# Two-layer token mixer with attention, gated recurrence, convolution and feed-forward

A Trainium2 kernel in Tile, and a series of changes to it. Each change is traced through the code, then its result is given.

Weights arrive by DMA in `piece` blocks; ScalarE copies each block into an `F32R` high part, VectorE subtracts to get the low part, and TensorE adds three partial products per block into a PSUM tile. Generators held in `jobs` (head norms, softmax heads, the recurrence `hgrn`) advance at the `tick` at which they are due, so their instructions are written between the matmuls of `unit` and `rows`. The large working tiles and the PSUM tiles come from tags with fixed slot counts in `TAGS` and `BANKS`, and Tile derives the semaphores and slot waits from the reads and writes. In `hgrn` the off-diagonal scores of a head come from eight block levels, the diagonal comes from a column sum of `qk`, and the result is normalised with `rsqrt` and gated.

## The inputs

The reference program's inputs, by name, type and shape:

~~~text
x: float32 [1, 256, 2048]
mem: float32 [1, 256, 2048]
norm_gain: float32 [1, 2048]
mem_norm_gain: float32 [1, 2048]
w_in: float32 [1, 2048, 12300]
b_forget: float32 [1, 12]
q_gain_a: float32 [1, 64]
k_gain_a: float32 [1, 64]
sinks_a: float32 [1, 12]
q_gain_b: float32 [1, 64]
k_gain_b: float32 [1, 64]
q_gain_c: float32 [1, 128]
k_gain_c: float32 [1, 128]
w_mem_kv: float32 [1, 2048, 1024]
w_branch_a: float32 [1, 768, 2048]
w_branch_b: float32 [1, 768, 2048]
w_branch_c: float32 [1, 512, 2048]
w_out: float32 [1, 2048, 2048]
mem_2: float32 [1, 256, 2048]
w_in_2: float32 [1, 2048, 14336]
conv_mix_w_2: float32 [1, 3, 1024]
hg_lower_bounds_2: float32 [1, 1024]
hg_norm_w_2: float32 [1, 1024]
w_mem_kv_2: float32 [1, 2048, 2048]
w_branch_2: float32 [1, 3, 1024, 2048]
w_out_2: float32 [1, 2048, 2048]
norm_mix_pre_2: float32 [1, 2048]
norm_mix_post_2: float32 [1, 2048]
norm_mem_2: float32 [1, 2048]
norm_ffn_pre_2: float32 [1, 2048]
norm_ffn_post_2: float32 [1, 2048]
w_ffn_up_2: float32 [1, 2048, 11264]
conv_ffn_w_2: float32 [1, 3, 5632]
conv_ffn_b_2: float32 [1, 5632]
w_ffn_down_2: float32 [1, 5632, 2048]
~~~

## The kernel

This version passes the check below. Parts that the changes do not touch are left out, as marked.

~~~python
from contextlib import ExitStack, contextmanager
import concourse.bass as bass
import concourse.tile as tile
from concourse import mybir
from concourse._compat import with_exitstack
from concourse.masks import make_identity
F32 = mybir.dt.float32
F32R = mybir.dt.float32r
BF16 = mybir.dt.bfloat16
I8 = mybir.dt.int8
U8 = mybir.dt.uint8
AF = mybir.ActivationFunctionType
ALU = mybir.AluOpType
AX = mybir.AxisListType
P = 128
S = 256
D = 2048
NP = 8
KP = 4
UC = 256
EPS = 1e-6
NEG = -1e30
FFN = 5632
LN2_60 = 41.58883083359672
TWO_60 = float(2 ** 60)
class Kern:
    TAGS = {"h": 16, "m": 16, "ya": 8, "yb": 8, "ym": 8, "z": 8, "w": 5, "s": 3, "pt": 2, "e": 4}
    BANKS = {"u": 3, "m": 1, "a": 2, "b": 1, "o": 1}
    BOOST = 1500
    def __init__(self, ctx, tc):
        self.tc = tc
        self.nc = tc.nc
        pool = lambda name, **kw: ctx.enter_context(tc.tile_pool(name=name, bufs=1, **kw))
        self.cp = pool("const")
        self.wp = pool("weights")
        self.hp = pool("acts")
        self.pp = pool("psum", space=bass.MemoryType.PSUM)
        self.n = 0
        self.now = self.next = self.rowed = 0
        self.jobs = []
        self.exps = True
    def const(self, shape, dt=F32, name="c"):
        self.n += 1
        return self.cp.tile(shape, dt, name=f"{name}{self.n}", tag=f"{name}{self.n}")
    def t(self, tag, dt=F32, shape=None):
        self.n += 1
        return self.hp.tile(shape or [P, 2, S], dt, name=f"{tag}{self.n}", tag=tag,
                            bufs=self.TAGS[tag])
    def of(self, tag):
        return lambda dt=F32: self.t(tag, dt)
    def wide(self, tag):
        return self.t(tag, shape=[P, 2 * UC])
    def w(self):
        return self.t("w")
    def e(self, shape=None):
        return self.t("e", shape=shape or [P, S])
    def small(self, cols, name="sm", bufs=6, p=P):
        self.n += 1
        return self.hp.tile([p, cols], F32, name=f"{name}{self.n}", tag=name, bufs=bufs)
    def stat(self):
        return self.small(2, "st", 12)
    def ps(self, tag, shape=None):
        self.n += 1
        return self.pp.tile(shape or [P, 2, S], F32, name=f"{tag}{self.n}", tag=tag,
                            bufs=self.BANKS[tag])
    def first(self, boost=1):
        return self.tc.high_priority(offset=int(boost * self.BOOST))
    def exp_ln(self):
        self.tc.keep_in_program_order(
            self.nc.scalar.preload_act_table_set("natural_log_exp_and_others"))
    @contextmanager
    def in_order(self, engines):
        traced = self.nc.cur_bb.bb.instructions
        n = len(traced)
        yield
        for eng in engines:
            mine = [i for i in traced[n:] if i.engine == eng]
            for a, b in zip(mine, mine[1:]):
                self.tc.add_manual_dep(
                    b, a.name,
                    mybir.DependencyInfo(mybir.DependencyClass.NoSync, mybir.DependencyReason.DATA),
                    reason="in_order")
    def sigmoid(self, out, x):
        with self.first():
            self.nc.scalar.activation(out, x, AF.Sigmoid)
            if self.jobs or self.exps:
                self.exp_ln()
    def start(self, gen, delay=0):
        job = [self.now + delay, gen]
        self.jobs.append(job)
        if delay == 0:
            self.step(job)
        return job
    def queue(self, gen, gap=2):
        at = max(self.now + 1, self.next)
        self.next = at + gap
        return self.start(gen, at - self.now)
    def step(self, job):
        while True:
            try:
                wait = next(job[1])
            except StopIteration:
                self.jobs.remove(job)
                return
            if wait:
                job[0] = self.now + wait
                return
    def tick(self):
        self.now += 1
        for job in list(self.jobs):
            if job[0] <= self.now:
                self.step(job)
    def finish(self, jobs=None):
        while any(j in self.jobs for j in (list(self.jobs) if jobs is None else jobs)):
            self.tick()
    def piece(self, srcs, nk, cols):
        nc = self.nc
        self.n += 1
        raw, wh, wl = [
            self.wp.tile([P, KP * UC], dt, name=f"{tag}{self.n}", tag=tag, bufs=4)[:, :nk * cols]
            .rearrange("p (k c) -> p k c", k=nk)
            for tag, dt in (("raw", F32), ("wh", F32R), ("wl", F32R))]
        with self.first():
            for c0, src in srcs:
                n = src.shape[2]
                nc.sync.dma_start(out=raw[:, :, c0:c0 + n], in_=src)
            nc.scalar.copy(wh, raw)
            nc.vector.tensor_tensor(wl, raw, wh.bitcast(F32), op=ALU.subtract)
        return wh, wl
    def unit(self, W, kt, c0, acts, tok=False, perm=None, cols=UC, before=None,
# ... lines 131 to 134 left out
        for k0 in range(0, kt, KP):
            nk = min(KP, kt - k0)
            if perm is None:
                srcs = [(0, W[:, k0:k0 + nk, c0:c0 + cols])]
            else:
                srcs = [(d, W[:, k0:k0 + nk, s:s + n]) for d, s, n in perm]
            wh, wl = ready[k0 // KP] if ready else self.piece(srcs, nk, cols)
            step = nk if before is None else 2
            for j0 in range(0, nk, step):
                js = range(j0, min(nk, j0 + step))
                if before is not None:
                    while made < min(ahead((k0 + j0) // 2), kt // 2):
                        before(made)
                        made += 1
                order = [(m, j, part) for low in range(2) for m in range(2 if cols > P else 1)
                         for j in js for part in ((2,) if low else (0, 1))]
                for m, j, part in order:
                    kk = k0 + j
                    x = acts[kk // 2][part == 1][:, kk % 2, :]
                    w = wl if part == 2 else wh
                    if tok:
                        out, a, b = ps[:, m, :cols], x[:, m * P:(m + 1) * P], w[:, j, :]
                    else:
                        n = min(P, cols)
                        out, a, b = ps[:n, m, :], w[:, j, m * P:m * P + n], x
                    nc.tensor.matmul(out, lhsT=a, rhs=b, start=first,
                                     stop=kk == kt - 1 and (m, j, part) == order[-1],
                                     skip_group_check=True)
                    first = False
# ... lines 164 to 166 left out
    def rows(self, W, kt, c0, acts, done=None):
        banks = ("u", "u", "u", "a")
        ps = []
        for t in range(2):
            ps.append(self.ps(banks[self.rowed % 4], [P, 2 * UC]))
            self.rowed += 1
        held = []
        def products(t, k0, w):
            for low in range(2):
                for j in range(2):
                    hi, lo = acts[k0 // 2]
                    for x, part in ((hi, 1),) if low else ((hi, 0), (lo, 0)):
                        self.nc.tensor.matmul(
                            ps[t], lhsT=x[:, j, t * P:(t + 1) * P], rhs=w[part][:, j, :],
                            start=k0 + j + low == 0 and x is hi,
                            stop=k0 + 2 == kt and j + low == 2)
        for k0 in range(0, kt, 2):
            w = self.piece([(0, W[:, k0:k0 + 2, c0:c0 + 2 * UC])], 2, 2 * UC)
            if done is None or k0 + 8 < kt:
                for t in range(2):
                    products(t, k0, w)
            else:
                held.append((k0, w))
            if k0 + 2 < kt:
                self.tick()
        if done is not None:
            for t in range(2):
                for piece in held:
                    products(t, *piece)
                done(t, ps[t])
        return ps
    def split(self, src, alloc):
        hi, lo = alloc(F32R), alloc(F32R)
        with self.first():
            self.nc.scalar.copy(hi, src)
            self.nc.vector.tensor_tensor(lo, src, hi.bitcast(F32), op=ALU.subtract)
        return hi, lo
    def rsqrt(self, out, ms, t):
        self.nc.scalar.activation(out, ms, AF.Ln, bias=self.eps)
        self.nc.vector.tensor_scalar(t, ms, EPS, None, op0=ALU.add)
        self.rsqrt_end(out, t)
    def rsqrt_end(self, out, t):
        nc = self.nc
        nc.scalar.activation(out, out, AF.Exp, scale=-0.5)
        nc.vector.tensor_tensor(t, t, out, op=ALU.mult)
        nc.vector.scalar_tensor_tensor(t, t, -0.5, out, op0=ALU.mult, op1=ALU.mult)
        nc.vector.scalar_tensor_tensor(out, t, 1.5, out, op0=ALU.add, op1=ALU.mult)
    def rs_of(self, ss, boost=1):
        nc = self.nc
        n = ss.shape[1]
        with self.first(boost):
            ms, rs = self.stat()[:, :n], self.small(2, "rs", 6)[:, :n]
            nc.vector.tensor_reduce(ms, ss, axis=AX.X, op=ALU.add)
            nc.scalar.activation(rs, ms, AF.Ln, bias=self.eps, scale=1.0 / D)
            nc.vector.tensor_scalar(ms, ms, 1.0 / D, EPS, op0=ALU.mult, op1=ALU.add)
            self.rsqrt_end(rs, ms)
        return rs
    def square(self, ss, x, t, c):
        self.n += 1
        junk = self.hp.tile([P, 2 * UC], BF16, name=f"junk{self.n}", tag="junk", bufs=2)
        self.nc.scalar.activation(junk[:, :x.shape[1]], x, AF.Square,
                                  accum_out=ss[:, t, c:c + 1])
    def squares(self, ss, x, c):
        for t in range(2):
            self.square(ss, x[t], t, c)
    def sums(self, n):
        return self.small(2 * n, "ss", 3).rearrange("p (t c) -> p t c", t=2)
    def load_rows(self, src, alloc, eng):
        nat = []
        for c in range(NP):
            x = alloc()
            eng.dma_start(out=x, in_=src[:, :, c * UC:(c + 1) * UC])
            nat.append((x[:, 0, :], x[:, 1, :]))
        return nat
    def turned(self, x, c, gain, alloc, boost=1):
        nc = self.nc
        tp = self.ps("boaa"[c % 4])
        for t in range(2):
            for f in range(2):
                nc.tensor.transpose(tp[:, f, t * P:(t + 1) * P], x[t][:, f * P:(f + 1) * P],
                                    self.ident)
        hi, lo = alloc(F32R), alloc(F32R)
        with self.first(boost):
            gcs = [gain[:, 2 * c + f:2 * c + f + 1] for f in range(2)]
            for f in range(2):
                nc.scalar.mul(hi[:, f, :], tp[:, f, :], gcs[f])
            for f in range(2):
                nc.vector.scalar_tensor_tensor(lo[:, f, :], tp[:, f, :], gcs[f],
                                               hi[:, f, :].bitcast(F32), op0=ALU.mult,
                                               op1=ALU.subtract)
        return hi, lo
    def normed(self, nat, rs, gain, allocs, out):
        for c, x in enumerate(nat):
            for t in range(2):
                self.nc.vector.tensor_scalar(x[t], x[t], rs[:, t:t + 1], None, op0=ALU.mult)
            yield 1
            out.append(self.turned(x, c, gain, allocs[c % len(allocs)]))
    def spread(self, rs, RS):
        nc = self.nc
        ps = self.ps("m", [P, S])
        for t in range(2):
            dg = self.e([P, P])
            nc.vector.tensor_scalar(dg, self.ident, rs[:, t:t + 1], float(P), op0=ALU.mult,
                                    op1=ALU.mult)
            nc.tensor.matmul(ps[:, t * P:(t + 1) * P], lhsT=self.mean, rhs=dg, start=True,
                             stop=True)
        nc.vector.tensor_copy(RS, ps)
    def head_norm(self, ps, ones, gain, tag, tick=True):
        nc = self.nc
        out = self.t(tag)
        def job():
            with self.first():
                sq = self.w()
                hi, lo = self.t("w", F32R), self.t("w", F32R)
                nc.scalar.activation(sq, ps, AF.Square)
                nc.scalar.copy(hi, sq)
                nc.vector.tensor_tensor(lo, sq, hi.bitcast(F32), op=ALU.subtract)
            yield 2
            ms = self.ps("m")
            for i, part in enumerate((hi, lo)):
                nc.tensor.matmul(ms.rearrange("p a b -> p (a b)"), lhsT=ones,
                                 rhs=part.rearrange("p a b -> p (a b)"), start=i == 0, stop=i == 1)
            with self.first():
                self.rsqrt(out, ms, sq)
                nc.vector.scalar_tensor_tensor(out, ps, gain, out, op0=ALU.mult, op1=ALU.mult)
        self.start(job())
        if tick:
            self.tick()
        return out
    def gated(self, out_ps, sz, hi, lo):
        nc = self.nc
        y = self.e(list(sz.shape))
        nc.vector.tensor_tensor(y, out_ps, sz, op=ALU.mult)
        nc.scalar.copy(hi, y)
        nc.vector.tensor_tensor(lo, y, hi.bitcast(F32), op=ALU.subtract)
    def silu(self, ps, tag):
        nc = self.nc
        out = self.t(tag)
        with self.first():
            sg = self.w()
            self.sigmoid(sg, ps)
            nc.vector.tensor_tensor(out, ps, sg, op=ALU.mult)
        self.tick()
        return out
    def copied(self, ps, tag, scale=None):
        out = self.t(tag)
        with self.first():
            if scale is None:
                self.nc.scalar.copy(out, ps)
            elif isinstance(scale, float):
                self.nc.scalar.mul(out, ps, scale)
            else:
                for t in range(2):
                    self.nc.scalar.mul(out[:, t, :], ps[:, t, :], scale[:, t:t + 1])
        self.tick()
        return out
    def windowed_pt(self, s):
        nc = self.nc
        tp = self.ps("b", [P, 3 * P])
        for i in range(3):
            nc.tensor.transpose(tp[:, i * P:(i + 1) * P], s[:, i * P:(i + 1) * P], self.ident)
        pt = self.t("pt", shape=[P, 3 * P])
        nc.vector.tensor_copy(pt, tp)
        return pt
    def softmax(self, sc):
        nc = self.nc
        m = self.stat()
        nc.vector.tensor_reduce(m, sc, axis=AX.X, op=ALU.max, negate=True)
        p = self.t("s")
        den = self.stat()
        for t in range(2):
            nc.scalar.activation(p[:, t, :], sc[:, t, :], AF.Exp, bias=m[:, t:t + 1],
                                 accum_out=den[:, t:t + 1])
        r = self.stat()
        nc.vector.reciprocal(r, den)
        for t in range(2):
            nc.vector.tensor_scalar(p[:, t, :], p[:, t, :], r[:, t:t + 1], None, op0=ALU.mult)
        return p
    def full_pt(self, p):
        nc = self.nc
        tp = self.ps("b")
        for k in range(2):
            for t in range(2):
                nc.tensor.transpose(tp[:, k, t * P:(t + 1) * P], p[:, t, k * P:(k + 1) * P],
                                    self.ident)
        pt = self.t("pt")
        nc.vector.tensor_copy(pt, tp)
        return pt
@with_exitstack
def body(ctx, tc, ins, out, dbg=None):
    nc = tc.nc
    K = Kern(ctx, tc)
# ... lines 359 to 365 left out
    nc.scalar.preload_act_table_set("natural_log_exp_and_others")
    K.eps = K.const([P, 1], name="eps")
    nc.vector.memset(K.eps, EPS)
    K.ident = K.const([P, P], name="ident")
    with tc.high_priority():
        make_identity(nc, K.ident)
    def columns(parts, name, eng, bank="b", tag="e"):
        raw = K.t(tag, shape=[P, P])
        n = sum(src.shape[0] for src in parts)
        res = K.const([P, n], name=name)
        n = 0
        for src in parts:
            nr, w = src.shape
            for i in range(P // w):
                eng.dma_start(out=raw[n:n + nr, i * w:(i + 1) * w], in_=src)
            n += nr
        def turn():
            tp = K.ps(bank, [P, P])
            nc.tensor.transpose(tp[:, :n], raw[:n, :], K.ident[:n, :n])
            nc.vector.tensor_copy(res, tp[:, :n])
        return res, turn
    with tc.high_priority(offset=2 * K.BOOST):
        g_mem, turn = columns([rows(a["mem_norm_gain"])], "v0", nc.scalar, "m")
        turn()
    ones_h, ones_b = [K.const([P, P], F32R, name="ones") for _ in range(2)]
    K.mean = ones_h.bitcast(F32)
    t = K.e([P, P])
    nc.vector.memset(t, 1.0 / P)
    nc.vector.tensor_copy(ones_h, t)
    t = K.e([P, P])
    nc.vector.memset(t, 0.0)
    for i in range(2):
        nc.vector.memset(t[i * 64:(i + 1) * 64, i * 64:(i + 1) * 64], 1.0 / 64)
    nc.vector.tensor_copy(ones_b, t)
    w_in = kview(a["w_in"][0])
    wm = kview(a["w_mem_kv"][0])
    mem = []
    def load_mem():
        with K.first():
            c, x = len(mem), K.t("ya")
            nc.sync.dma_start(out=x, in_=tok(a["mem"])[:, :, c * UC:(c + 1) * UC])
            mem.append((x[:, 0, :], x[:, 1, :]))
    memh = []
    def turn_mem(c):
        while len(mem) < min(NP, c + 2):
            load_mem()
        memh.append(K.turned(mem[c], c, g_mem, K.of("m"), 2))
    def raw_keys(ps):
        t = K.t("z")
        with K.first():
            nc.scalar.copy(t, ps)
        return t
    ENG = mybir.EngineType
    load_mem()
    with K.in_order([ENG.Activation, ENG.DVE]):
        turn_mem(0)
        turn_mem(1)
        mk_ps = K.unit(wm, 16, 0, memh, before=turn_mem, ahead=lambda g: g + 4)
    mk = [raw_keys(mk_ps)]
    last = [i for i in nc.cur_bb.bb.instructions if i.engine == ENG.Activation][-1]
    xn = K.load_rows(tok(a["x"]), K.of("ym"), nc.sync)
    v1, turn_v1 = columns([rows(a["norm_gain"]), rows(a["norm_mix_pre_2"]), rows(a["norm_mem_2"]),
                  rows(a["norm_ffn_pre_2"]), rows(a["hg_lower_bounds_2"]), rows(a["hg_norm_w_2"]),
                  a["q_gain_a"], a["k_gain_a"], a["q_gain_b"], a["k_gain_b"], a["q_gain_c"],
                  a["k_gain_c"], rows3(a["conv_mix_w_2"])], "v1", nc.gpsimd)
    g_x, g_mix, g_mem2, g_ffn = [v1[:, 16 * i:16 * i + 16] for i in range(4)]
    lbT, hgw, hgain, conv_mix = v1[:, 64:72], v1[:, 72:80], v1[:, 80:86], v1[:, 86:110]
    hx = []
    rs_of = {}
    def first_norms():
# ... lines 436 to 456 left out
    K.finish()
    hg_q = K.const([P, 3], name="hgq")
    for i, f in enumerate((0.125, 0.125, float(P ** -0.5))):
        nc.vector.tensor_scalar(col(hg_q, i), col(hgain, 2 * i), f, None, op0=ALU.mult)
    sinks = K.const([P, 12], name="sink")
    nc.gpsimd.dma_start(out=sinks, in_=a["sinks_a"][0].partition_broadcast(P))
    bfor = K.const([12, 1], name="bfor")
    nc.gpsimd.dma_start(out=bfor, in_=a["b_forget"].rearrange("o h -> h o"))
    cw = a["conv_ffn_w_2"]
    v2, turn_v2 = columns([rows(cw[:, 0, :]), rows(cw[:, 1, :])], "v2", nc.gpsimd, tag="ya")
    v3, turn_v3 = columns([rows(cw[:, 2, :]), rows(a["conv_ffn_b_2"])], "v3", nc.gpsimd,
                          tag="ya")
    yh = {}
    def causal_probs(s, nm, dx):
        den = K.stat()
        for t, sl in ((0, slice(0, P)), (1, slice(P, 3 * P))):
            nc.scalar.activation(s[:, sl], s[:, sl], AF.Exp, bias=nm[:, t:t + 1],
                                 accum_out=den[:, t:t + 1])
        if dx is not None:
            e = K.stat()
            nc.scalar.activation(e, nm, AF.Exp, bias=dx)
            nc.vector.tensor_tensor(den, den, e, op=ALU.add)
        r = K.stat()
        nc.vector.reciprocal(r, den)
        for t, sl in ((0, slice(0, P)), (1, slice(P, 3 * P))):
            nc.vector.tensor_scalar(s[:, sl], s[:, sl], r[:, t:t + 1], None, op0=ALU.mult)
    def causal_pv(h, pt, pv, vpad):
        nc.tensor.matmul(pv, lhsT=vpad[:, 0, :], rhs=pt[:, :S], start=h % 2 == 0, stop=False,
                         skip_group_check=True)
        nc.tensor.matmul(pv[:, P:], lhsT=vpad[:, 1, :], rhs=pt[:, S:], start=False,
                         stop=h % 2 == 1, skip_group_check=True)
    def scores(sc, q, k):
        nc.tensor.matmul(sc[:, :P], lhsT=q[:, :P], rhs=k[:, :P], start=True, stop=True)
        nc.tensor.matmul(sc[:, P:], lhsT=q[:, P:], rhs=k, start=True, stop=True)
    def gate_y(pv, u, sz, name):
        if u % 2 == 0:
            yh.setdefault(name, []).append((K.t("y" + name, F32R), K.t("y" + name, F32R)))
        hi, lo = yh[name][-1]
        K.gated(pv, sz[u // 2][:, u % 2, :], hi[:, u % 2, :], lo[:, u % 2, :])
    vpads = []
    for i in range(2):
        t = K.t("yb", shape=[P, 2, 2, P])
        nc.gpsimd.memset(t, 0.0)
        vpads += [t[:, 0], t[:, 1]]
    def pad_v(h, src, c0):
        half = h % 2
        t = vpads[(h // 2 % 2) * 2 + half]
        nc.gpsimd.tensor_copy(t[:, :, half * 64:half * 64 + 64], src[:, :, c0:c0 + 64])
        return t
    OB = 2048
# ... lines 507 to 513 left out
    def neg_log1p_exp(out, x):
        nc.scalar.activation(out, x, AF.Exp, scale=-1.0)
        nc.scalar.activation(out, out, AF.Ln, bias=1.0)
# ... lines 517 to 528 left out
    def turn_cum():
        yield 4
        cT_ps = K.ps("b", [P, 2, 12])
        for t in range(2):
            nc.tensor.transpose(cT_ps[:, t, :], cum[:, t * P:(t + 1) * P], K.ident[:12, :12])
        nc.vector.tensor_copy(cT, cT_ps)
        yield 2
        turn_v2()
        yield 2
        turn_v3()
# ... lines 539 to 541 left out
    PROBS = 4
# ... lines 543 to 641 left out
    def query_a(c):
        perm = [(m * P + i * 64, tiles[2 * c + m][i] * 64, 64) for m in range(2) for i in range(2)]
        qa.append(K.head_norm(K.unit(w_in, 16, 0, hx, perm=perm), ones_b, col(hg_q, 0), "m"))
    def gate_a(c):
        za.append(K.silu(K.unit(w_in, 16, 1280 + c * UC, hx), "z"))
# ... lines 647 to 667 left out
        def gate(i, c):
            W, c0 = gates[i]
            g = K.unit(W, 16, c0 + c * UC, hx)
            sg = K.w()
            K.sigmoid(sg, g)
            K.tick()
            return sg
# ... lines 675 to 712 left out
    for c in range(NP // 2):
# ... lines 714 to 722 left out
        for t in range(2):
            nc.gpsimd.dma_start(out=x1[:, t, cs], in_=y[t])
        K.squares(ss, y, c)
        nat += halves(y)
# ... lines 727 to 734 left out
    K.finish([x_job])
    lb = K.const([P, 8], name="lb")
    t0 = K.const([P, 8], name="lbt")
    nc.vector.tensor_tensor(t0, lbT, lbT, op=ALU.subtract)
    nc.scalar.activation(t0, t0, AF.Exp)
    nc.vector.reciprocal(lb, t0)
    nc.vector.tensor_tensor(t0, t0, lb, op=ALU.mult)
    nc.vector.tensor_tensor(lb, t0, t0, op=ALU.subtract)
    nc.vector.tensor_scalar(lb, lb, 0.0, 1.0, op0=ALU.max, op1=ALU.min)
    oml = K.const([P, 8], name="oml")
    nc.vector.tensor_scalar(oml, lb, -1.0, 1.0, op0=ALU.mult, op1=ALU.add)
    llb = K.const([P, 8], name="llb")
    nc.vector.tensor_scalar(llb, lb, 1e-30, None, op0=ALU.add)
    nc.scalar.activation(llb, llb, AF.Ln, scale=TWO_60)
    nc.vector.tensor_scalar(llb, llb, LN2_60, None, op0=ALU.subtract)
    l1m = K.const([P, 8], name="l1m")
    nc.vector.tensor_scalar(l1m, oml, 2.0 ** -63, None, op0=ALU.max)
    nc.scalar.activation(l1m, l1m, AF.Ln)
    levels = (128, 64, 32, 16, 8, 4, 2, 1)
    masks = {}
    mt = K.e([P, P])
    for L in levels[1:]:
        m8 = K.const([P, P // 2], I8, name="mask")
        nc.gpsimd.memset(mt, 1.0)
        v = mt.rearrange("p (b l) -> p b l", l=2 * L)
        nb = P // (2 * L)
        nc.gpsimd.affine_select(out=v, in_=v, pattern=[[-2 * L, nb], [0, 2 * L]],
                                compare_op=ALU.is_ge, fill=0.0, base=0, channel_multiplier=1)
        nc.gpsimd.affine_select(out=v, in_=v, pattern=[[2 * L, nb], [0, 2 * L]],
                                compare_op=ALU.is_gt, fill=0.0, base=L, channel_multiplier=-1)
        nc.gpsimd.tensor_copy(m8.rearrange("p (b l) -> p b l", l=L), v[:, :, L:])
        masks[L] = m8.bitcast(U8)
    diagonal = K.ident.bitcast(mybir.dt.int32)
    reset = K.t("m")
    nc.gpsimd.memset(reset, 1.0)
    nc.gpsimd.memset(reset.rearrange("p a (c l) -> p (a c) l", l=64)[:, :, 0:1], 0.0)
    st = [K.t("m", shape=[P, 3 * P]) for _ in range(2)]
    for t in st:
        nc.gpsimd.memset(t, 0.0)
    qks = [K.t("m") for _ in range(3)]
    for t in qks:
        nc.gpsimd.memset(t, 0.0)
    yb2 = []
    OF, OQ, OV, OG = 4096, 3072, 5120, 6144
    def forget(f_ps, c):
# ... lines 780 to 782 left out
        neg_log1p_exp(az, az)
        nc.vector.scalar_tensor_tensor(ls, f_ps, 0.0, az, op0=ALU.min, op1=ALU.subtract)
        nc.vector.tensor_tensor(kk, ls, f_ps, op=ALU.subtract)
        nc.scalar.activation(kk, kk, AF.Exp)
        for j in range(2):
            h = 2 * c + j
            nc.vector.tensor_scalar(kk[:, j, :], kk[:, j, :], col(oml, h), 1e-30, op0=ALU.mult,
                                    op1=ALU.subtract)
            nc.vector.tensor_scalar(ls[:, j, :], ls[:, j, :], col(l1m, h), None, op0=ALU.add)
            nc.vector.tensor_scalar(lf[:, j, :], ls[:, j, :], col(llb, h), None, op0=ALU.max)
            nc.vector.scalar_tensor_tensor(ls[:, j, :], ls[:, j, :], col(llb, h), lf[:, j, :],
                                           op0=ALU.min, op1=ALU.subtract)
        nc.scalar.activation(ls, ls, AF.Exp)
        nc.scalar.activation(ls, ls, AF.Ln, bias=1.0)
        nc.vector.tensor_tensor(lf, lf, ls, op=ALU.add)
        flat = lambda t: t.rearrange("p a s -> p (a s)")
        nc.vector.tensor_tensor_scan(flat(b), flat(reset), flat(lf), 0.0, op0=ALU.mult, op1=ALU.add)
        return kk, b
    def hgrn(c, b, q, kk, v, sgate, hi, lo):
        for j in range(2):
            h = 2 * c + j
            bj, qj, kj = b[:, j, :], q[:, j, :], kk[:, j, :]
            stt = st[j]
            sd = stt.rearrange("p (a b) -> p a b", a=3)
            diag = sd[:, 0::2, :]
            qk = K.t("pt", shape=[P, S])
            nc.vector.scalar_tensor_tensor(qk, qj, float(P), kj, op0=ALU.mult, op1=ALU.mult)
            ends = K.small(4, "ends", 2)
            nc.vector.tensor_copy(ends, bj[:, 63::64])
            def scaled(i):
                L = levels[i]
                nd = K.t("s", shape=[P, S])
                if L == 128:
                    nc.vector.tensor_scalar(nd[:, 0:64], bj[:, 0:64], ends[:, 0:1], -1.0,
                                            op0=ALU.subtract, op1=ALU.mult)
                    nc.vector.tensor_scalar(nd[:, 0:64], nd[:, 0:64], ends[:, 1:2], None,
                                            op0=ALU.add)
                    nc.vector.tensor_scalar(nd[:, 64:128], bj[:, 64:128], ends[:, 1:2], -1.0,
                                            op0=ALU.subtract, op1=ALU.mult)
                    nc.vector.tensor_copy(nd[:, 128:192], bj[:, 128:192])
                    nc.vector.tensor_scalar(nd[:, 192:256], bj[:, 192:256], ends[:, 2:3], None,
                                            op0=ALU.add)
                else:
                    nb = S // (2 * L)
                    bv = bj.rearrange("p (b e l) -> p b e l", b=nb, e=2)
                    nv = nd.rearrange("p (b e l) -> p b e l", b=nb, e=2)
                    mid = bv[:, :, 0, L - 1:L].broadcast_to([P, nb, L])
                    nc.gpsimd.tensor_tensor(nv[:, :, 0, :], mid, bv[:, :, 0, :], op=ALU.subtract)
                    if L == 64:
                        nc.vector.tensor_copy(nv[:, :, 1, :], bv[:, :, 1, :])
                    else:
                        nc.vector.tensor_tensor(nv[:, :, 1, :], bv[:, :, 1, :], mid,
                                                op=ALU.subtract)
                nc.scalar.activation(nd, nd, AF.Exp)
                qs, ks = qks[i % 3][:, 0, :], qks[i % 3][:, 1, :]
                half = lambda t, e: t.rearrange("p (b e l) -> p b e l", e=2, l=L)[:, :, e, :]
                nc.vector.tensor_tensor(qs[:, :P].rearrange("p (b l) -> p b l", l=L),
                                        half(qj, 1), half(nd, 1), op=ALU.mult)
                nc.gpsimd.tensor_tensor(half(ks, 0), half(kj, 0), half(nd, 0), op=ALU.mult)
            def level(i):
                L = levels[i]
                qs, ks = qks[i % 3][:, 0, :], qks[i % 3][:, 1, :]
                if L == 128:
                    sp = K.ps("a", [P, P])
                    nc.tensor.matmul(sp, lhsT=ks[:, :P], rhs=qs[:, :P], start=True, stop=True)
                    nc.scalar.copy(sd[:, 1, :], sp)
                    return
                nb = P // (2 * L)
                sp = K.ps("a", [P, 2, P // 2])
                for t in range(2):
                    nc.tensor.matmul(sp[:, t, :], lhsT=ks[:, t * P:(t + 1) * P],
                                     rhs=qs[:, t * 64:(t + 1) * 64], start=True, stop=True)
                right = diag.rearrange("p t (b e l) -> p t b e l", e=2, l=L)[:, :, :, 1, :]
                mask = masks[L].rearrange("p (b l) -> p b l", l=L)
                nc.vector.copy_predicated(right, mask.unsqueeze(1).broadcast_to([P, 2, nb, L]),
                                          sp.rearrange("p t (b l) -> p t b l", l=L))
            scaled(0)
            yield 1
            dp = K.ps("a", [P, 2, P])
            nc.tensor.matmul(dp.rearrange("p a b -> p (a b)"), lhsT=K.mean, rhs=qk, start=True,
                             stop=True)
            nc.vector.copy_predicated(diag, diagonal.unsqueeze(1).broadcast_to([P, 2, P]), dp)
            scaled(1)
            yield 1
            for i in range(len(levels)):
                level(i)
                if i + 2 < len(levels):
                    scaled(i + 2)
                yield 1
            o = K.ps("o", [P, S])
            vs = slice(j * P, (j + 1) * P)
            nc.tensor.matmul(o, lhsT=v[:, 0, vs], rhs=stt[:, :S], start=True, stop=False,
                             skip_group_check=True)
            nc.tensor.matmul(o[:, P:], lhsT=v[:, 1, vs], rhs=stt[:, S:], start=False, stop=True,
                             skip_group_check=True)
            sq = K.e()
            nc.scalar.activation(sq, o, AF.Square)
            yield 1
            ms = K.ps("m", [P, S])
            nc.tensor.matmul(ms, lhsT=K.mean, rhs=sq, start=True, stop=True)
            K.rsqrt(sq, ms, K.t("w", shape=[P, S]))
            nc.vector.scalar_tensor_tensor(sq, o, col(hgw, h), sq, op0=ALU.mult, op1=ALU.mult)
            K.gated(sq, sgate[:, j, :], hi[:, j, :], lo[:, j, :])
    def hgrn_pair(c):
        f_ps = K.unit(w2, 16, OF + c * UC, hx)
        with K.first():
            kk, b = forget(f_ps, c)
        K.tick()
        q_ps = K.unit(w2, 16, OQ + c * UC, hx)
        with K.first():
            sg, q = K.w(), K.t("z")
            K.sigmoid(sg, q_ps)
            nc.vector.scalar_tensor_tensor(q, q_ps, float(P ** -0.5), sg, op0=ALU.mult,
                                           op1=ALU.mult)
        K.tick()
        v = K.copied(K.unit(w2, 16, OV + c * UC, hx, tok=True), "z")
        sgate = K.silu(K.unit(w2, 16, OG + c * UC, hx), "m")
        hi, lo = K.t("yb", F32R), K.t("yb", F32R)
        yb2.append((hi, lo))
        last = max([j[0] for j in hg_jobs if j in K.jobs] + [K.now]) - K.now
        hg_jobs.append(K.start(chain(hgrn(c, b, q, kk, v, sgate, hi, lo)), last + 1))
    hg_jobs = []
    running = []
    def chain(gen):
        running.append(gen)
        while running[0] is not gen:
            yield 1
        yield from gen
        running.pop(0)
    def conv3(src, dst, taps, bias):
        if bias is None:
            nc.scalar.mul(dst, src, taps[2])
        else:
            nc.scalar.activation(dst, src, AF.Identity, scale=taps[2], bias=bias)
        for d, w in ((1, taps[1]), (2, taps[0])):
            nc.vector.scalar_tensor_tensor(dst[:, d:], src[:, :S - d], w, dst[:, d:],
                                           op0=ALU.mult, op1=ALU.add)
    ya2 = []
    def conv_pair(c):
        cc = K.unit(w2, 16, 1024 + c * UC, hx)
        u, y = K.w(), K.w()
        with K.first():
            nc.scalar.copy(u, cc)
        K.tick()
        cv = K.unit(w2, 16, 2048 + c * UC, hx)
# ... lines 928 to 939 left out
    def head_m(h, q):
        sc = K.ps("a")
        for t in range(2):
            for k in range(2):
                nc.tensor.matmul(sc[:, t, :], lhsT=q[:, k, t * P:(t + 1) * P], rhs=mk2[h][:, k, :],
                                 start=k == 0, stop=k == 1)
        p = K.softmax(sc)
# ... lines 947 to 950 left out
        for d in range(2):
            for k in range(2):
                nc.tensor.matmul(o[:, d, :], lhsT=mv2[h][:, k, d * P:(d + 1) * P], rhs=pt[:, k, :],
                                 start=k == 0, stop=k == 1)
        ym2.append(K.split(o, K.of("ym")))
# ... lines 956 to 970 left out
    def post_gain(src, cs):
        t = K.wide("s")
        nc.gpsimd.dma_start(out=t, in_=src[0, cs].partition_broadcast(P))
        return t
# ... lines 975 to 1000 left out
    def add(c):
        with K.first():
            for t in range(2):
                nc.vector.scalar_tensor_tensor(mix[c][t], mix[c][t], rs[:, t:t + 1], x1r[c][t],
                                               op0=ALU.mult, op1=ALU.add)
        for t in range(2):
            nc.gpsimd.dma_start(out=x2[:, t, c * UC:(c + 1) * UC], in_=mix[c][t])
    def residual(c):
        if c + 1 < NP:
            add(c + 1)
        if c == 2:
            ready.append(up_piece(12))
        hx.append(K.turned(mix[c], c, g_ffn, K.of("h")))
        if c > 1:
            K.squares(ss, mix[c - 2], c - 2)
    RS = K.small(S, "RS", 1)
# ... lines 1017 to 1050 left out
    def finish(t, ps):
        with K.first():
            K.square(ss, ps, t, NP // 2 - 1)
            rs = K.rs_of(ss[:, t:t + 1, :])
            nc.vector.tensor_tensor(fo[-1][t], ps, gr, op=ALU.mult)
        for c in range(NP // 2):
            nc.vector.scalar_tensor_tensor(fo[c][t], fo[c][t], rs, xr[c][t], op0=ALU.mult,
                                           op1=ALU.add)
            nc.sync.dma_start(out=tok(out)[:, t, 2 * c * UC:2 * (c + 1) * UC], in_=fo[c][t])
# ... lines 1060 to 1073 left out
_INS = ["x", "mem", "norm_gain", "mem_norm_gain", "w_in", "b_forget", "q_gain_a", "k_gain_a",
# ... lines 1075 to 1079 left out
def kernel(**inputs):
# ... lines 1081 to 1085 left out
    for name in _INS:
        arr = _np.ascontiguousarray(inputs[name])
        arrays[f"in_{name}"] = arr
        args[name] = nc.dram_tensor(f"in_{name}", arr.shape, F32, kind="ExternalInput").ap()
    out = nc.dram_tensor("out_0", (1, S, D), F32, kind="ExternalOutput").ap()
# ... lines 1091 to 1095 left out
~~~

## The check

Each version is built for the chip and then run in the instruction-level simulator with its race detector on. The run must end, and the outputs must be finite and agree with the reference within bounds. A version can fail by a data race (a PSUM bank conflict among them), a semaphore race, a deadlock, NaN or inf, wrong values, a read of memory that it has not written, or a refusal by the build. The simulator fills memory that was never written with NaN and refuses most reads of bytes that still belong to an earlier tile. Tile gives a tile its slot at its first write; tiles of one tag take their slots in the order in which the code first writes them, while other ready work may be reordered; a deadlock over slots is found when the kernel is built.

## Change 1, to the kernel above

~~~diff
--- before.py
+++ after.py
@@ -806,7 +806,7 @@
             sd = stt.rearrange("p (a b) -> p a b", a=3)
             diag = sd[:, 0::2, :]
             qk = K.t("pt", shape=[P, S])
-            nc.vector.scalar_tensor_tensor(qk, qj, float(P), kj, op0=ALU.mult, op1=ALU.mult)
+            nc.vector.tensor_tensor(qk, qj, kj, op=ALU.mult)
             ends = K.small(4, "ends", 2)
             nc.vector.tensor_copy(ends, bj[:, 63::64])
             def scaled(i):
~~~

The change forms `qk` as the plain product of `qj` and `kj`, dropping the `float(P)` factor that `scalar_tensor_tensor` applied. Two things are to be checked: whether `qk` is still fully written in its `pt` slot before the `dp` matmul reads it, and whether the `dp` matmul with `K.mean` as `lhsT` still gives the column sums of `qj * kj` at the scale `diag` needs.

`qj` and `kj` are the `[P, S]` slices `q[:, j, :]` and `kk[:, j, :]`. The new `nc.vector.tensor_tensor(qk, qj, kj, op=ALU.mult)` writes all 256 columns on all 128 partitions of `qk`. The only reader is the `dp` matmul with `rhs=qk`, and Tile makes it wait for that write and keeps the `pt` slot until it has read. The first place holds.

`K.mean` is `ones_h.bitcast(F32)`, and `ones_h` is copied from a tile set to `1.0 / P`, so every entry is 1/128. The Trainium skill's TensorE page gives a matmul as `lhsT.T @ rhs`, so each row of `dp` is the column sum of `qk` divided by 128. With `qk` a plain product, nothing multiplies the 128 back.

`copy_predicated(diag, ...)` puts these values on the diagonal. The off-diagonal entries come from `sp`, whose matmuls of `ks` and `qs` carry no 1/128. The diagonal is therefore 128 times too small against its neighbours, and the later `rsqrt`, which rescales a whole column of `o`, cannot restore the ratio. The recurrence output is wrong.

Verdict: it gives wrong values.

Result: the version gave wrong values.

~~~text
output 0 (1, 256, 2048): relative error 4.928e-01 (under 2e-2 is asked for); farthest at (0, 134, 456): -19.118192672729492 for 485.142822265625
~~~

## Change 2, to the kernel above

~~~diff
--- before.py
+++ after.py
@@ -201,8 +201,9 @@
             self.nc.scalar.copy(hi, src)
             self.nc.vector.tensor_tensor(lo, src, hi.bitcast(F32), op=ALU.subtract)
         return hi, lo
-    def rsqrt(self, out, ms, t):
-        self.nc.scalar.activation(out, ms, AF.Ln, bias=self.eps)
+    def rsqrt(self, out, ms):
+        t = self.stat() if out.shape[-1] <= 4 else self.t("w", shape=list(out.shape))
+        self.nc.scalar.activation(out, ms, AF.Ln, bias=self.eps[:out.shape[0]])
         self.nc.vector.tensor_scalar(t, ms, EPS, None, op0=ALU.add)
         self.rsqrt_end(out, t)
     def rsqrt_end(self, out, t):
@@ -266,9 +267,8 @@
         ps = self.ps("m", [P, S])
         for t in range(2):
             dg = self.e([P, P])
-            nc.vector.tensor_scalar(dg, self.ident, rs[:, t:t + 1], float(P), op0=ALU.mult,
-                                    op1=ALU.mult)
-            nc.tensor.matmul(ps[:, t * P:(t + 1) * P], lhsT=self.mean, rhs=dg, start=True,
+            nc.vector.tensor_scalar(dg, self.ident, rs[:, t:t + 1], None, op0=ALU.mult)
+            nc.tensor.matmul(ps[:, t * P:(t + 1) * P], lhsT=self.ones, rhs=dg, start=True,
                              stop=True)
         nc.vector.tensor_copy(RS, ps)
     def head_norm(self, ps, ones, gain, tag, tick=True):
@@ -277,18 +277,15 @@
         def job():
             with self.first():
                 sq = self.w()
-                hi, lo = self.t("w", F32R), self.t("w", F32R)
                 nc.scalar.activation(sq, ps, AF.Square)
-                nc.scalar.copy(hi, sq)
-                nc.vector.tensor_tensor(lo, sq, hi.bitcast(F32), op=ALU.subtract)
             yield 2
             ms = self.ps("m")
-            for i, part in enumerate((hi, lo)):
-                nc.tensor.matmul(ms.rearrange("p a b -> p (a b)"), lhsT=ones,
-                                 rhs=part.rearrange("p a b -> p (a b)"), start=i == 0, stop=i == 1)
+            nc.tensor.matmul(ms.rearrange("p a b -> p (a b)"), lhsT=ones,
+                             rhs=sq.rearrange("p a b -> p (a b)"), start=True, stop=True)
             with self.first():
-                self.rsqrt(out, ms, sq)
-                nc.vector.scalar_tensor_tensor(out, ps, gain, out, op0=ALU.mult, op1=ALU.mult)
+                r = self.w()
+                self.rsqrt(r, ms)
+                nc.vector.scalar_tensor_tensor(out, ps, gain, r, op0=ALU.mult, op1=ALU.mult)
         self.start(job())
         if tick:
             self.tick()
@@ -387,16 +384,14 @@
     with tc.high_priority(offset=2 * K.BOOST):
         g_mem, turn = columns([rows(a["mem_norm_gain"])], "v0", nc.scalar, "m")
         turn()
-    ones_h, ones_b = [K.const([P, P], F32R, name="ones") for _ in range(2)]
-    K.mean = ones_h.bitcast(F32)
-    t = K.e([P, P])
-    nc.vector.memset(t, 1.0 / P)
-    nc.vector.tensor_copy(ones_h, t)
-    t = K.e([P, P])
-    nc.vector.memset(t, 0.0)
+    ones = K.ones = K.const([P, P], name="ones")
+    nc.vector.memset(ones, 1.0)
+    ones_h = K.const([P, P], name="onesh")
+    nc.vector.memset(ones_h, 1.0 / P)
+    ones_b = K.const([P, P], name="onesb")
+    nc.vector.memset(ones_b, 0.0)
     for i in range(2):
-        nc.vector.memset(t[i * 64:(i + 1) * 64, i * 64:(i + 1) * 64], 1.0 / 64)
-    nc.vector.tensor_copy(ones_b, t)
+        nc.vector.memset(ones_b[i * 64:(i + 1) * 64, i * 64:(i + 1) * 64], 1.0 / 64)
     w_in = kview(a["w_in"][0])
     wm = kview(a["w_mem_kv"][0])
     mem = []
@@ -411,7 +406,7 @@
             load_mem()
         memh.append(K.turned(mem[c], c, g_mem, K.of("m"), 2))
     def raw_keys(ps):
-        t = K.t("z")
+        t = K.w()
         with K.first():
             nc.scalar.copy(t, ps)
         return t
@@ -859,7 +854,7 @@
             scaled(0)
             yield 1
             dp = K.ps("a", [P, 2, P])
-            nc.tensor.matmul(dp.rearrange("p a b -> p (a b)"), lhsT=K.mean, rhs=qk, start=True,
+            nc.tensor.matmul(dp.rearrange("p a b -> p (a b)"), lhsT=ones, rhs=qk, start=True,
                              stop=True)
             nc.vector.copy_predicated(diag, diagonal.unsqueeze(1).broadcast_to([P, 2, P]), dp)
             scaled(1)
@@ -879,8 +874,8 @@
             nc.scalar.activation(sq, o, AF.Square)
             yield 1
             ms = K.ps("m", [P, S])
-            nc.tensor.matmul(ms, lhsT=K.mean, rhs=sq, start=True, stop=True)
-            K.rsqrt(sq, ms, K.t("w", shape=[P, S]))
+            nc.tensor.matmul(ms, lhsT=ones_h, rhs=sq, start=True, stop=True)
+            K.rsqrt(sq, ms)
             nc.vector.scalar_tensor_tensor(sq, o, col(hgw, h), sq, op0=ALU.mult, op1=ALU.mult)
             K.gated(sq, sgate[:, j, :], hi[:, j, :], lo[:, j, :])
     def hgrn_pair(c):
~~~

The change replaces the split `F32R` averaging by plain fp32 matmuls with `ones`, `ones_h` and `ones_b`, gives `rsqrt` its own scratch, and puts the `raw_keys` copy in `w`. Two things are to be checked: whether the scale in `qk` and the entries of `dp`'s `lhsT` multiply to one, and whether the five `w` slots serve `raw_keys`, `head_norm` and `rsqrt` without a cycle of waits.

`qk` is still formed by `scalar_tensor_tensor(qk, qj, float(P), kj, ...)`, so it holds 128 times `qj * kj`. The `dp` matmul now takes `lhsT=ones`, and `nc.vector.memset(ones, 1.0)` fills that matrix. The column sum is multiplied by 128 · 1 = 128. In `spread` both sides moved together: `dg` lost its `float(P)` and its `lhsT` became `self.ones`, product one. At `dp` only the matrix moved.

In `head_norm`, `sq` is last read by the `ms` matmul, and `r` is first written by an `Ln` that reads `ms`; `t` is last read inside `rsqrt_end`. The `raw_keys` tile holds the same copy under another tag. A cycle of waits over `w` slots would stop the build, not alter a number.

So the first place decides. `copy_predicated(diag, ...)` stores diagonal scores 128 times too large, while the entries from `sp` keep weight one. Normalising `o` by its own mean square scales both alike and leaves the ratio wrong, so the gated values are wrong.

Verdict: it gives wrong values.

Result: the version gave wrong values.

~~~text
output 0 (1, 256, 2048): relative error 2.802e-01 (under 2e-2 is asked for); farthest at (0, 25, 1685): 153.700927734375 for -164.18836975097656
~~~

## Change 3, to the kernel above

~~~diff
--- before.py
+++ after.py
@@ -201,8 +201,9 @@
             self.nc.scalar.copy(hi, src)
             self.nc.vector.tensor_tensor(lo, src, hi.bitcast(F32), op=ALU.subtract)
         return hi, lo
-    def rsqrt(self, out, ms, t):
-        self.nc.scalar.activation(out, ms, AF.Ln, bias=self.eps)
+    def rsqrt(self, out, ms):
+        t = self.stat() if out.shape[-1] <= 4 else self.t("w", shape=list(out.shape))
+        self.nc.scalar.activation(out, ms, AF.Ln, bias=self.eps[:out.shape[0]])
         self.nc.vector.tensor_scalar(t, ms, EPS, None, op0=ALU.add)
         self.rsqrt_end(out, t)
     def rsqrt_end(self, out, t):
@@ -266,9 +267,8 @@
         ps = self.ps("m", [P, S])
         for t in range(2):
             dg = self.e([P, P])
-            nc.vector.tensor_scalar(dg, self.ident, rs[:, t:t + 1], float(P), op0=ALU.mult,
-                                    op1=ALU.mult)
-            nc.tensor.matmul(ps[:, t * P:(t + 1) * P], lhsT=self.mean, rhs=dg, start=True,
+            nc.vector.tensor_scalar(dg, self.ident, rs[:, t:t + 1], None, op0=ALU.mult)
+            nc.tensor.matmul(ps[:, t * P:(t + 1) * P], lhsT=self.ones, rhs=dg, start=True,
                              stop=True)
         nc.vector.tensor_copy(RS, ps)
     def head_norm(self, ps, ones, gain, tag, tick=True):
@@ -277,18 +277,15 @@
         def job():
             with self.first():
                 sq = self.w()
-                hi, lo = self.t("w", F32R), self.t("w", F32R)
                 nc.scalar.activation(sq, ps, AF.Square)
-                nc.scalar.copy(hi, sq)
-                nc.vector.tensor_tensor(lo, sq, hi.bitcast(F32), op=ALU.subtract)
             yield 2
             ms = self.ps("m")
-            for i, part in enumerate((hi, lo)):
-                nc.tensor.matmul(ms.rearrange("p a b -> p (a b)"), lhsT=ones,
-                                 rhs=part.rearrange("p a b -> p (a b)"), start=i == 0, stop=i == 1)
+            nc.tensor.matmul(ms.rearrange("p a b -> p (a b)"), lhsT=ones,
+                             rhs=sq.rearrange("p a b -> p (a b)"), start=True, stop=True)
             with self.first():
-                self.rsqrt(out, ms, sq)
-                nc.vector.scalar_tensor_tensor(out, ps, gain, out, op0=ALU.mult, op1=ALU.mult)
+                r = self.w()
+                self.rsqrt(r, ms)
+                nc.vector.scalar_tensor_tensor(out, ps, gain, r, op0=ALU.mult, op1=ALU.mult)
         self.start(job())
         if tick:
             self.tick()
@@ -387,16 +384,14 @@
     with tc.high_priority(offset=2 * K.BOOST):
         g_mem, turn = columns([rows(a["mem_norm_gain"])], "v0", nc.scalar, "m")
         turn()
-    ones_h, ones_b = [K.const([P, P], F32R, name="ones") for _ in range(2)]
-    K.mean = ones_h.bitcast(F32)
-    t = K.e([P, P])
-    nc.vector.memset(t, 1.0 / P)
-    nc.vector.tensor_copy(ones_h, t)
-    t = K.e([P, P])
-    nc.vector.memset(t, 0.0)
+    ones = K.ones = K.const([P, P], name="ones")
+    nc.vector.memset(ones, 1.0)
+    ones_h = K.const([P, P], name="onesh")
+    nc.vector.memset(ones_h, 1.0 / P)
+    ones_b = K.const([P, P], name="onesb")
+    nc.vector.memset(ones_b, 0.0)
     for i in range(2):
-        nc.vector.memset(t[i * 64:(i + 1) * 64, i * 64:(i + 1) * 64], 1.0 / 64)
-    nc.vector.tensor_copy(ones_b, t)
+        nc.vector.memset(ones_b[i * 64:(i + 1) * 64, i * 64:(i + 1) * 64], 1.0 / 64)
     w_in = kview(a["w_in"][0])
     wm = kview(a["w_mem_kv"][0])
     mem = []
@@ -806,7 +801,7 @@
             sd = stt.rearrange("p (a b) -> p a b", a=3)
             diag = sd[:, 0::2, :]
             qk = K.t("pt", shape=[P, S])
-            nc.vector.scalar_tensor_tensor(qk, qj, float(P), kj, op0=ALU.mult, op1=ALU.mult)
+            nc.vector.tensor_tensor(qk, qj, kj, op=ALU.mult)
             ends = K.small(4, "ends", 2)
             nc.vector.tensor_copy(ends, bj[:, 63::64])
             def scaled(i):
@@ -859,7 +854,7 @@
             scaled(0)
             yield 1
             dp = K.ps("a", [P, 2, P])
-            nc.tensor.matmul(dp.rearrange("p a b -> p (a b)"), lhsT=K.mean, rhs=qk, start=True,
+            nc.tensor.matmul(dp.rearrange("p a b -> p (a b)"), lhsT=ones, rhs=qk, start=True,
                              stop=True)
             nc.vector.copy_predicated(diag, diagonal.unsqueeze(1).broadcast_to([P, 2, P]), dp)
             scaled(1)
@@ -879,8 +874,8 @@
             nc.scalar.activation(sq, o, AF.Square)
             yield 1
             ms = K.ps("m", [P, S])
-            nc.tensor.matmul(ms, lhsT=K.mean, rhs=sq, start=True, stop=True)
-            K.rsqrt(sq, ms, K.t("w", shape=[P, S]))
+            nc.tensor.matmul(ms, lhsT=ones_h, rhs=sq, start=True, stop=True)
+            K.rsqrt(sq, ms)
             nc.vector.scalar_tensor_tensor(sq, o, col(hgw, h), sq, op0=ALU.mult, op1=ALU.mult)
             K.gated(sq, sgate[:, j, :], hi[:, j, :], lo[:, j, :])
     def hgrn_pair(c):
~~~

The change replaces split `F32R` averaging by plain fp32 matmuls with three constant matrices, drops the `float(P)` factors from `dg` and `qk`, and lets `rsqrt` allocate its scratch. Two things are to be checked: whether each matmul's constant matrix matches the scale of its `rhs` in `spread`, `dp` and the norms, and whether the five `w` slots hold `sq`, `r` and `t` beside the other live `w` tiles.

`ones` holds 1.0, `ones_h` 1/128, and `ones_b` 1/64 inside two 64 by 64 blocks and 0 elsewhere. In `spread`, `dg` is `ident` times `rs`, so a column sum with `self.ones` is `rs` itself. `qk` is the plain product, and `dp` with `lhsT=ones` is its plain sum, at the weight that `sp` has. The norms multiply an unscaled square by `ones_h` or `ones_b`, which gives the mean over 128 or 64 partitions. Each pair is fp32 on both sides, and every scale is right.

A `head_norm` job first writes `sq`, whose last reader is the single `ms` matmul. `r` is first written by an `Ln` that reads `ms`, so after that matmul. `t` ends in `rsqrt_end`, `r` in the closing multiply. A job holds one slot before its matmul and two after it, where it held `sq`, `hi` and `lo` together. A job resumes two ticks after its start and `head_norm` by default ticks after each start, so at most one other job's `sq` is live then, and three of five are taken. A `sg` in `silu` ends at the next multiply, and the `[P, S]` scratch of `hgrn` keeps its tag and place.

Verdict: it passes the check.

Result: the version passed the check.
